# Hybrid state-space and stick-breaking attention trunk with two gated feed-forward layers

A Trainium2 kernel in Tile, and a series of changes to it. Each change is traced through the code, then its result is given.

The residual stream `h` stays in SBUF as 16 column blocks of 272 tokens, and most weights stream in through `load` on the sync queue. `halves` splits each weight tile into F32R high and low parts, and `mac` accumulates three products per K-tile in one PSUM bank. The state-space layer runs eight head groups: `ssd_project` computes gates and convolutions, while a generator `ssd_scan` per group is advanced step by step through `pump`, so that its work is interleaved with projections. It scans three token blocks of 128, 128 and 16 rows, with decays read back from the DRAM tile `cumD`. A feed-forward layer, stick-breaking attention and a second feed-forward layer follow; the semaphores and slot waits come from the dependencies recorded per tile in program order.

## The inputs

The reference program's inputs, by name, type and shape:

~~~text
x: float32 [1, 256, 2048]
meta_tokens: float32 [16, 2048]
norm_mix: float32 [2, 2048]
norm_ffn: float32 [2, 2048]
ssd_in_proj: float32 [1, 2048, 10304]
ssd_conv_w: float32 [1, 4, 6144]
ssd_conv_b: float32 [1, 6144]
ssd_dt_bias: float32 [1, 64]
ssd_a_log: float32 [1, 64]
ssd_d: float32 [1, 64]
ssd_norm: float32 [1, 4096]
ssd_out_proj: float32 [1, 4096, 2048]
kv_norm: float32 [2048]
w_kv: float32 [2048, 4096]
sb_w_q: float32 [1, 2048, 2048]
sb_w_o: float32 [1, 2048, 2048]
ffn_gate_up: float32 [2, 2048, 11264]
ffn_down: float32 [2, 5632, 2048]
final_norm: float32 [2048]
~~~

## The kernel

This version passes the check below.

~~~python
from contextlib import ExitStack
import concourse.bass as bass
import concourse.tile as tile
from concourse import mybir
F32 = mybir.dt.float32
F32R = mybir.dt.float32r
AF = mybir.ActivationFunctionType
ALU = mybir.AluOpType
PSUM = bass.MemoryType.PSUM
DRAM = bass.MemoryType.DRAM
P = 128
D = 2048
KD = D // P
SEQ = 256
META = 16
T = SEQ + META
G = 8
HPG = 8
HD = 64
NH = G * HPG
DI = 4096
GT = DI // G // P
FF = 5632
KF = FF // P
CONV = 4
EPS = 1e-6
WC = 8
LC = 8
BLK = [(0, 128), (128, 256), (256, 272)]
QRY = [(0, 128), (128, 272), (256, 272)]
OQ = 128
SCALE = 128 ** -0.5
NEG = -1e30
FILLERS = 4
WAKE = 10
RAW = 5
def trunk(tc, a, out):
    nc = tc.nc
    V, S, PE = nc.vector, nc.scalar, nc.tensor
    with tc.tile_pool(name="const", bufs=1) as cp, \
            tc.tile_pool(name="up", bufs=1) as upool, \
            tc.tile_pool(name="wt", bufs=1) as wp, \
            tc.tile_pool(name="st", bufs=2) as sp, \
            tc.tile_pool(name="dram", bufs=1, space=DRAM) as dp, \
            tc.tile_pool(name="pp", bufs=4, space=PSUM) as pp, \
            tc.tile_pool(name="pr", bufs=1, space=PSUM) as prp:
        cp.tile([P, 8], F32, name="fill")
        h = cp.tile([P, KD, T], F32, name="h")
        gam = cp.tile([P, 6, KD], F32, name="gam")
        nc.sync.dma_start(gam, a["gam"])
        cw = cp.tile([P, CONV + 1, 48], F32, name="cw")
        gd = cp.tile([P, 2, 32], F32, name="gd")
        hd = cp.tile([NH, 2], F32, name="hd")
        ones = cp.tile([P, P], F32, name="ones")
        V.memset(ones, 1.0)
        epst = cp.tile([P, 1], F32, name="epst")
        V.memset(epst, EPS)
        warm = cp.tile([P, 1], F32, name="warm")
        S.activation(warm, epst, AF.Identity)
        ident = cp.tile([P, P], F32, name="ident")
        nc.gpsimd.memset(ident, 0.0)
        nc.gpsimd.affine_select(out=ident, in_=ident, compare_op=ALU.not_equal, fill=1.0,
                                base=0, pattern=[[-1, P]], channel_multiplier=1)
        causal = cp.tile([P, T - OQ], F32, name="causal")
        nc.gpsimd.memset(causal, 1.0)
        nc.gpsimd.affine_select(out=causal, in_=causal, compare_op=ALU.is_ge, fill=0.0,
                                base=0, pattern=[[1, T - OQ]], channel_multiplier=-1)
        sel = cp.tile([P, P], F32, name="sel")
        nc.gpsimd.memset(sel, 1.0)
        nc.gpsimd.affine_select(out=sel, in_=sel, compare_op=ALU.is_ge, fill=0.0,
                                base=-(P - 1), pattern=[[0, P]], channel_multiplier=1)
        uid = [0]
        def nm(s):
            uid[0] += 1
            return f"{s}_{uid[0]}"
        def load(src, k0, n, m=P):
            raw = wp.tile([P, LC, P], F32, tag="raw", name=nm("raw"), bufs=RAW)
            b0 = k0 // LC * LC
            b1 = min(b0 + LC, src.shape[0] // (P * m))
            piece = src[b0 * P * m:b1 * P * m].rearrange("(p k c) -> p k c", p=P, c=m)
            nc.sync.dma_start(raw[:, :n, :m], piece[:, k0 - b0:k0 - b0 + n, :])
            return raw
        def halves(raw, n, m=P):
            hi = wp.tile([P, WC, P], F32R, tag="hi", name=nm("hi"), bufs=5)
            S.copy(hi[:, :n, :m], raw[:, :n, :m])
            lo = wp.tile([P, WC, P], F32R, tag="lo", name=nm("lo"), bufs=4)
            V.tensor_tensor(out=lo[:, :n, :m], in0=raw[:, :n, :m],
                            in1=hi[:, :n, :m].bitcast(F32), op=ALU.subtract)
            return hi, lo
        def mac(ps, hi, lo, j, x, k, first, last, m=P):
            n = x.shape[-1]
            wh, wl, xh, xl = hi[:, j, :m], lo[:, j, :m], x[:, k, 0, :], x[:, k, 1, :]
            PE.matmul(ps[:, :n], wh, xh, start=first, stop=False)
            PE.matmul(ps[:, :n], wh, xl, start=False, stop=False)
            PE.matmul(ps[:, :n], wl, xh, start=False, stop=last)
        def project(src, x, m=P, o=None, then=None):
            K = x.shape[1]
            if o is None:
                o = pp.tile([P, 512], F32, tag="pp", name=nm("pp"))
            o = o[:m]
            for k0 in range(0, K, WC):
                c = min(WC, K - k0)
                if k0 % LC == 0:
                    raw = load(src, k0, min(LC, K - k0), m)
                hi, lo = halves(raw[:, k0 % LC:], c, m)
                for j in range(c):
                    mac(o, hi, lo, j, x, k0 + j, k0 + j == 0, k0 + j == K - 1, m)
                if k0 == 0 and then:
                    then()
            return o
        def project_block(srcs, x, then=None):
            K = x.shape[1]
            pss = [pp.tile([P, 512], F32, tag="pp", name=nm("pp")) for _ in srcs]
            for k0 in range(0, K, WC):
                c = min(WC, K - k0)
                for ps, src in zip(pss, srcs):
                    hi, lo = halves(load(src, k0, c), c)
                    for j in range(c):
                        mac(ps, hi, lo, j, x, k0 + j, k0 + j == 0, k0 + j == K - 1)
                    pump()
                if k0 == 0 and then:
                    then()
            return pss
        def times(dst, ps, r):
            V.tensor_tensor(out=dst, in0=ps[:, :r.shape[-1]], in1=r, op=ALU.mult)
        def residual(hm, ps):
            V.tensor_tensor(out=hm, in0=ps[:, :hm.shape[-1]], in1=hm, op=ALU.add)
        def split_scaled(dst, k, src, gcol):
            S.activation(dst[:, k, 0, :], src, AF.Identity, scale=gcol)
            V.scalar_tensor_tensor(out=dst[:, k, 1, :], in0=src, scalar=gcol,
                                   in1=dst[:, k, 0, :].bitcast(F32),
                                   op0=ALU.mult, op1=ALU.subtract)
        def sumsq(acc, src, first):
            n = src.shape[-1]
            if first:
                S.activation(acc, src, AF.Square)
            else:
                sq = sp.tile([P, T], F32, tag="sq", name=nm("sq"))
                S.activation(sq[:, :n], src, AF.Square)
                V.tensor_tensor(out=acc, in0=acc, in1=sq[:, :n], op=ALU.add)
        def rstd(dst, acc, width, more=()):
            n = acc.shape[-1]
            ps = prp.tile([P, 512], F32, tag="pr", name=nm("pr"))
            parts = [acc, *more]
            for i, part in enumerate(parts):
                PE.matmul(ps[:, :n], ones, part, start=i == 0, stop=i == len(parts) - 1)
            sd = sp.tile([P, T], F32, tag="ms", name=nm("sd"), bufs=1)[:, :n]
            S.activation(sd, ps[:, :n], AF.Sqrt, bias=epst, scale=1.0 / width)
            V.reciprocal(dst, sd)
        side = []
        def pump(steps=1):
            while side and steps:
                if next(side[0], True):
                    side.pop(0)
                steps -= 1
        rB = cp.tile([P, T], F32, name="rB")
        acc = cp.tile([P, T], F32, name="acc")
        u = upool.tile([P, KD, 2, T], F32R, tag="u", name="u0")
        first = [pp.tile([P, 512], F32, tag="pp", name=nm("pp")) for _ in range(GT)]
        wake = prp.tile([P, 512], F32, tag="pr", name="wake")
        for i in range(WAKE):
            PE.matmul(wake[:, :P], ones, ones, start=True, stop=True)
        k = 0
        for c in (1, 1, 2, 2, 2, 2, 2, 2, 2):
            nc.sync.dma_start(h[:, k:k + c, :], a["hT"][:, k:k + c, :])
            raw = wp.tile([P, LC, P], F32, tag="raw", name=nm("raw"), bufs=RAW)
            r4 = raw[:, :GT * c].rearrange("p (m k) c -> p m k c", m=GT)
            b0 = k // LC * LC
            piece = a["w_in"][32:32 + GT, b0 * P * P:(b0 + LC) * P * P].rearrange("m (p k c) -> p m k c", p=P, c=P)
            nc.sync.dma_start(r4, piece[:, :, k - b0:k - b0 + c, :])
            if k == 8:
                nc.sync.dma_start(cw, a["conv"])
                nc.sync.dma_start(gd, a["gd"])
                nc.sync.dma_start(hd, a["hd"])
            for i in range(k, k + c):
                split_scaled(u, i, h[:, i, :], gam[:, 0, i:i + 1])
            hi, lo = halves(raw, GT * c)
            for m in range(GT):
                for i in range(c):
                    mac(first[m], hi, lo, c * m + i, u, k + i, k + i == 0, k + i == KD - 1)
            for i in range(k, k + c):
                sumsq(acc, h[:, i, :], i == 0)
            k += c
        with tc.tile_pool(name="ssd0", bufs=1) as q0, \
                tc.tile_pool(name="ptr", bufs=1, space=PSUM) as ptp, \
                tc.tile_pool(name="py", bufs=2, space=PSUM) as pyp, \
                ExitStack() as ctx:
            xins = []
            for i in range(4):
                xi = q0.tile([P, T + CONV - 1], F32, name=f"xin{i}")
                V.memset(xi[:, :CONV - 1], 0.0)
                xins.append(xi)
            cumD = dp.tile([NH, T], F32, name="cumD")
            cumT = q0.tile([P, 3, NH], F32, name="cumT")
            dtT = q0.tile([P, 3, NH], F32, name="dtT")
            wT = q0.tile([P, NH], F32, name="wT")
            ybuf = [q0.tile([P, 2 * GT, 2, T], F32R, name=f"y{i}") for i in range(2)]
            with tc.tile_pool(name="dtp", bufs=1) as dq:
                psd = project(a["w_dt"], u, m=NH, o=ptp.tile([P, 512], F32, tag="pt", name=nm("pt")),
                              then=lambda: rstd(rB, acc, D))[:, :T]
                for j in range(GT):
                    V.tensor_tensor(out=xins[j][:, CONV - 1:], in0=first[j][:, :T], in1=rB, op=ALU.mult)
                v = dq.tile([NH, T], F32, name="v")
                V.tensor_tensor(out=v, in0=psd, in1=rB[:NH], op=ALU.mult)
                V.tensor_scalar(v, v, hd[:, 0:1], None, ALU.add)
                e = dq.tile([NH, T], F32, name="e")
                S.activation(e, v, AF.Abs)
                S.activation(e, e, AF.Exp, scale=-1.0)
                den = dq.tile([NH, T], F32, name="den")
                V.tensor_scalar(den, e, 2.0, None, ALU.add)
                V.reciprocal(den, den)
                V.tensor_tensor(out=e, in0=e, in1=den, op=ALU.mult)
                s2 = dq.tile([NH, T], F32, name="s2")
                V.tensor_tensor(out=s2, in0=e, in1=e, op=ALU.mult)
                V.tensor_scalar(den, s2, 1.0 / 17.0, None, ALU.mult)
                for c in (15, 13, 11, 9, 7, 5, 3):
                    V.scalar_tensor_tensor(out=den, in0=den, scalar=1.0 / c, in1=s2,
                                           op0=ALU.add, op1=ALU.mult)
                V.scalar_tensor_tensor(out=den, in0=den, scalar=1.0, in1=e,
                                       op0=ALU.add, op1=ALU.mult)
                V.tensor_scalar(v, v, 0.0, None, ALU.max)
                dt = dq.tile([NH, T], F32, name="dt")
                V.scalar_tensor_tensor(out=dt, in0=den, scalar=2.0, in1=v,
                                       op0=ALU.mult, op1=ALU.add)
                na = dq.tile([NH, 1], F32, name="na")
                S.activation(na, hd[:, 1:2], AF.Exp)
                da = dq.tile([NH, T], F32, name="da")
                V.tensor_scalar(da, dt, na, -1.0, ALU.mult, ALU.mult)
                cum = dq.tile([NH, T], F32, name="cum")
                one = dq.tile([NH, T - OQ], F32, name="one")
                V.memset(one, 1.0)
                for b0, b1 in ((0, OQ), (OQ, T)):
                    V.tensor_tensor_scan(cum[:, b0:b1], one[:, :b1 - b0], da[:, b0:b1],
                                         0.0, ALU.mult, ALU.add)
                nc.sync.dma_start(cumD, cum)
                early = {}
                for ct in (32, 40):
                    early[ct] = project(a["w_in"][32 + ct], u, o=pyp.tile([P, 512], F32, tag="py", name=nm("pe")))
                pt = ptp.tile([P, 512], F32, tag="pt", name=nm("pt"))
                for b, (b0, b1) in enumerate(BLK):
                    n = b1 - b0
                    PE.transpose(pt[:n, b * NH:(b + 1) * NH], cum[:, b0:b1], ident[:NH, :NH])
                    PE.transpose(pt[:n, (3 + b) * NH:(4 + b) * NH], dt[:, b0:b1], ident[:NH, :NH])
                for b, (b0, b1) in enumerate(BLK):
                    n = b1 - b0
                    V.tensor_copy(cumT[:n, b, :], pt[:n, b * NH:(b + 1) * NH])
                    V.tensor_copy(dtT[:n, b, :], pt[:n, (3 + b) * NH:(4 + b) * NH])
                pl = prp.tile([P, 512], F32, tag="pr", name=nm("pl"))
                PE.matmul(pl[:, :NH], sel, cumT[:, 0, :], start=True, stop=True)
                V.tensor_tensor(out=wT, in0=pl[:, :NH], in1=cumT[:, 0, :], op=ALU.subtract)
                S.activation(wT, wT, AF.Exp)
                V.tensor_tensor(out=wT, in0=wT, in1=dtT[:, 0, :], op=ALU.mult)
            q1 = ctx.enter_context(tc.tile_pool(name="ssd1", bufs=1))
            q2 = ctx.enter_context(tc.tile_pool(name="ssd2", bufs=2))
            cnt = [0]
            def conv_tile(ct, dst):
                xi = xins[cnt[0] % 4]
                cnt[0] += 1
                if cnt[0] > GT:
                    ps = early.pop(ct, None)
                    times(xi[:, CONV - 1:], project(a["w_in"][32 + ct], u) if ps is None else ps, rB)
                ca = q2.tile([P, T], F32, tag="ca", name=nm("ca"))
                S.activation(ca, xi[:, 0:T], AF.Identity, scale=cw[:, 0, ct:ct + 1],
                             bias=cw[:, CONV, ct:ct + 1])
                for i in range(1, CONV):
                    V.scalar_tensor_tensor(out=ca, in0=xi[:, i:i + T], scalar=cw[:, i, ct:ct + 1],
                                           in1=ca, op0=ALU.mult, op1=ALU.add)
                S.activation(dst, ca, AF.Silu)
            def ssd_project(g):
                xc = q2.tile([P, GT, T], F32, tag="xc", name=nm("xc"))
                if g == 0:
                    for j in range(GT):
                        conv_tile(j, xc[:, j, :])
                bc = q2.tile([P, 2, T], F32, tag="bc", name=nm("bc"))
                zs = q2.tile([P, GT, T], F32, tag="zs", name=nm("zs"))
                def gate_tile(j):
                    zt = q2.tile([P, T], F32, tag="zt", name=nm("zt"))
                    times(zt, project(a["w_in"][GT * g + j], u), rB)
                    S.activation(zs[:, j, :], zt, AF.Silu)
                    pump()
                convs = [(32 + g, bc[:, 0, :]), (40 + g, bc[:, 1, :])]
                if g > 0:
                    convs += [(GT * g + j, xc[:, j, :]) for j in range(GT)]
                for j in range(max(GT, len(convs))):
                    if j < len(convs):
                        conv_tile(*convs[j])
                        pump()
                    if j < GT:
                        gate_tile(j)
                side.append(ssd_scan(g, bc, xc, zs))
            def head_bcast(t, n, g):
                return t[:n, HPG * g:HPG * (g + 1)].unsqueeze(2).to_broadcast([n, HPG, HD])
            def ssd_scan(g, bc, xc, zs):
                gh = slice(HPG * g, HPG * (g + 1))
                xd, gm = [None] * 3, [None] * 3
                def transposed(b):
                    b0, b1 = BLK[b]
                    n = b1 - b0
                    pt = ptp.tile([P, 512], F32, tag="pt", name=nm("pt"))
                    for j in range(GT):
                        PE.transpose(pt[:n, j * P:(j + 1) * P], xc[:, j, b0:b1], ident)
                    return pt[:n].rearrange("p (h d) -> p h d", d=HD)
                def scaled(ph, t, n, tag):
                    x = q1.tile([P, HPG, HD], F32, tag=tag, name=nm("x"))
                    V.tensor_tensor(out=x[:n], in0=ph, in1=head_bcast(t, n, g), op=ALU.mult)
                    return x
                def load_decay(b):
                    (b0, b1), (c0, c1) = BLK[b], QRY[b]
                    n = b1 - b0
                    et = q2.tile([P, HPG, c1 - c0], F32, tag=f"et{b // 2}", name=nm("et"), bufs=3 - b // 2)
                    nc.sync.dma_start(et[:n], cumD[gh, c0:c1].partition_broadcast(n))
                    gm[b] = et
                def fall(b):
                    for i in range(HPG):
                        c = HPG * g + i
                        S.activation(gm[b][:, i, :], gm[b][:, i, :], AF.Relu, scale=-1.0, bias=cumT[:, b, c:c + 1])
                def mix(b):
                    n = BLK[b][1] - BLK[b][0]
                    V.tensor_tensor(out=gm[b][:n], in0=gm[b][:n],
                                    in1=cbd[b].unsqueeze(1).to_broadcast(list(gm[b][:n].shape)), op=ALU.mult)
                for b in range(3):
                    load_decay(b)
                ef = q2.tile([P, GT, T - OQ], F32, tag="ef", name=nm("ef"))
                cv = cumD[gh, OQ:].rearrange("(j i) q -> i j q", i=2)
                for i in range(2):
                    nc.sync.dma_start(ef[i * HD:(i + 1) * HD], cv[i].partition_broadcast(HD))
                pc = pyp.tile([P, 512], F32, tag="py", name=nm("pc"))
                PE.matmul(pc[:, 0:272], bc[:, 0, 0:128], bc[:, 1, :], start=True, stop=True)
                PE.matmul(pc[:, 272:416], bc[:, 0, 128:256], bc[:, 1, 128:], start=True, stop=True)
                PE.matmul(pc[:16, 416:432], bc[:, 0, 256:], bc[:, 1, 256:], start=True, stop=True)
                ph = transposed(0)
                cb = q2.tile([P, 432], F32, tag="cb", name=nm("cb"))
                V.tensor_tensor(out=cb[:, 0:128], in0=pc[:, 0:128], in1=causal[:, :128], op=ALU.mult)
                V.tensor_tensor(out=cb[:, 272:416], in0=pc[:, 272:416], in1=causal, op=ALU.mult)
                V.tensor_tensor(out=cb[:16, 416:432], in0=pc[:16, 416:432], in1=causal[:16, :16], op=ALU.mult)
                S.copy(cb[:, 128:272], pc[:, 128:272])
                cbd = [cb[:, 0:128], cb[:, 272:416], cb[:16, 416:432]]
                fall(0)
                yield
                xd[0] = scaled(ph, dtT[:, 0], P, "xd0")
                xw = scaled(ph, wT, P, "xw")
                fall(1)
                e2 = gm[2][:META]
                V.tensor_tensor(out=e2, in0=e2, in1=cumT[:META, 2, gh].unsqueeze(2).to_broadcast(list(e2.shape)),
                                op=ALU.subtract)
                V.tensor_scalar(e2, e2, 0.0, None, ALU.min)
                yield
                ph = transposed(1)
                xd[1] = scaled(ph, dtT[:, 1], P, "xd1")
                S.activation(gm[0], gm[0], AF.Exp, scale=-1.0)
                S.activation(gm[1], gm[1], AF.Exp, scale=-1.0)
                S.activation(e2, e2, AF.Exp)
                S.activation(ef, ef, AF.Exp)
                yield
                ph = transposed(2)
                xd[2] = scaled(ph, dtT[:, 2], META, "xd2")
                mix(0)
                yield
                mix(1)
                mix(2)
                yield
                ga = sp.tile([P, T], F32, tag="ga", name=nm("ga"))
                for j in range(GT):
                    py = pyp.tile([P, 512], F32, tag="py", name=nm("py"))
                    hp = slice(2 * j, 2 * j + 2)
                    for i in range(2):
                        for b, (c0, c1) in enumerate(QRY):
                            n = BLK[b][1] - BLK[b][0]
                            PE.matmul(py[i * HD:(i + 1) * HD, c0:c1], xd[b][:n, 2 * j + i, :],
                                      gm[b][:n, 2 * j + i, :], start=b < 2, stop=b != 1)
                    PE.matmul(py[:, T:T + T - OQ], xw[:, hp, :], cb[:, OQ:T], start=True, stop=True)
                    V.tensor_tensor(out=ef[:, j, :], in0=py[:, T:T + T - OQ], in1=ef[:, j, :], op=ALU.mult)
                    yt = q2.tile([P, T], F32, tag="yt", name=nm("yt"))
                    c = GT * g + j
                    V.scalar_tensor_tensor(out=yt, in0=xc[:, j, :], scalar=gd[:, 0, c:c + 1], in1=py[:, :T],
                                           op0=ALU.mult, op1=ALU.add)
                    V.tensor_tensor(out=yt[:, OQ:], in0=yt[:, OQ:], in1=ef[:, j, :], op=ALU.add)
                    V.tensor_tensor(out=zs[:, j, :], in0=yt, in1=zs[:, j, :], op=ALU.mult)
                    sumsq(ga, zs[:, j, :], j == 0)
                    yield
                rg = sp.tile([P, T], F32, tag="rg", name=nm("rg"))
                rstd(rg, ga, DI // G)
                yield
                yb = ybuf[g // 2 % 2][:, g % 2 * GT:(g % 2 + 1) * GT]
                for j in range(GT):
                    c = GT * g + j
                    V.scalar_tensor_tensor(out=zs[:, j, :], in0=zs[:, j, :], scalar=gd[:, 1, c:c + 1], in1=rg,
                                           op0=ALU.mult, op1=ALU.mult)
                    S.copy(yb[:, j, 0, :], zs[:, j, :])
                    V.tensor_tensor(out=yb[:, j, 1, :], in0=zs[:, j, :], in1=yb[:, j, 0, :].bitcast(F32),
                                    op=ALU.subtract)
            def out_project(g0, u_next):
                last = u_next is not None
                def finish(m, ps):
                    residual(h[:, m, :], ps)
                    if last:
                        split_scaled(u_next, m, h[:, m, :], gam[:, 2, m:m + 1])
                        sumsq(acc, h[:, m, :], m == 0)
                for m in range(KD):
                    src = a["w_out"][m, GT * g0 * P * P:GT * (g0 + 2) * P * P]
                    finish(m, project(src, ybuf[g0 // 2 % 2]))
                    if m % 2 or g0 == 4:
                        pump()
            for g in range(G):
                ssd_project(g)
                if g in (3, 5):
                    out_project(g - 3, None)
            out_project(4, None)
            pump(100)
            u = upool.tile([P, KD, 2, T], F32R, tag="u", name="u1")
            out_project(6, u)
        def ffn(layer, u, t0, finish):
            n = T - t0
            with tc.tile_pool(name=f"ffn{layer}", bufs=1) as fp, \
                    tc.tile_pool(name=f"fft{layer}", bufs=2) as ft:
                hid = fp.tile([P, KF, 2, n], F32R, name=f"hid{layer}")
                gu, dn = a["w_gu"][layer], a["w_down"][layer]
                r = rB[:, t0:]
                pre = project_block([gu[0], gu[KF], gu[1], gu[KF + 1]], u,
                                    lambda: rstd(r, acc[:, t0:], D))
                for m in range(KF):
                    gt = ft.tile([P, n], F32, tag="gt", name=nm("gt"))
                    times(gt, pre.pop(0) if pre else project(gu[m], u), r)
                    S.activation(gt, gt, AF.Silu)
                    ut = ft.tile([P, n], F32, tag="ut", name=nm("ut"))
                    times(ut, pre.pop(0) if pre else project(gu[KF + m], u), r)
                    V.tensor_tensor(out=ut, in0=ut, in1=gt, op=ALU.mult)
                    S.copy(hid[:, m, 0, :], ut)
                    V.tensor_tensor(out=hid[:, m, 1, :], in0=ut, in1=hid[:, m, 0, :].bitcast(F32),
                                    op=ALU.subtract)
                for i, ps in enumerate(project_block([dn[m] for m in range(FILLERS)], hid)):
                    finish(i, ps)
                for m in range(FILLERS, KD):
                    finish(m, project(dn[m], hid))
        ukv = [None]
        def finish0(m, ps):
            if m == 0:
                ukv[0] = upool.tile([P, KD, 2, T], F32R, tag="u", name="ukv")
            residual(h[:, m, :], ps)
            split_scaled(ukv[0], m, h[:, m, :], gam[:, 4, m:m + 1])
            sumsq(acc, h[:, m, :], m == 0)
        ffn(0, u, 0, finish0)
        ukv = ukv[0]
        with tc.tile_pool(name="att1", bufs=1) as b1p, \
                tc.tile_pool(name="att2", bufs=2) as b2p, \
                tc.tile_pool(name="psa", bufs=3, space=PSUM) as pap:
            uq = b1p.tile([P, KD, 2, SEQ], F32R, name="uq")
            for k in range(KD):
                split_scaled(uq, k, h[:, k, META:], gam[:, 1, k:k + 1])
            ob = b1p.tile([P, KD, 2, SEQ], F32R, name="ob")
            L0, L1 = META + 128, T
            W = L0 + L1
            mask = b1p.tile([P, W], F32, name="mask")
            nc.gpsimd.memset(mask, 0.0)
            for c0, c1, base in ((0, L0, META), (L0, W, META + 128)):
                nc.gpsimd.affine_select(out=mask[:, c0:c1], in_=mask[:, c0:c1], compare_op=ALU.is_gt,
                                        fill=NEG, base=base, pattern=[[-1, c1 - c0]], channel_multiplier=1)
            reset = b1p.tile([P, W], F32, name="reset")
            nc.gpsimd.memset(reset, 0.0)
            nc.gpsimd.memset(reset[:, L0 - 1:L0], 1.0)
            def attend(m, kT, vT, qT):
                pt = pap.tile([P, 512], F32, tag="at", name=nm("pt"))
                PE.transpose(pt[:META, 0:128], vT[:, 0:META], ident)
                PE.transpose(pt[:, 128:256], vT[:, META:META + 128], ident)
                PE.transpose(pt[:, 256:384], vT[:, META + 128:], ident)
                va = b2p.tile([META, P], F32, tag="va", name=nm("va"))
                vb = b2p.tile([P, 2, P], F32, tag="vb", name=nm("vb"))
                S.copy(va, pt[:META, 0:128])
                S.copy(vb, pt[:, 128:384].rearrange("p (b d) -> p b d", b=2))
                yield
                psc = pap.tile([P, 512], F32, tag="at", name=nm("psc"))
                PE.matmul(psc[:, :L0], qT[:, 0:128], kT[:, :L0], start=True, stop=True)
                PE.matmul(psc[:, L0:W], qT[:, 128:256], kT, start=True, stop=True)
                sc = b2p.tile([P, W], F32, tag="sc", name=nm("sc"))
                V.tensor_tensor(out=sc, in0=psc[:, :W], in1=mask, op=ALU.add)
                kp = b2p.tile([P, W], F32, tag="kp", name=nm("kp"))
                S.activation(kp, sc, AF.Sigmoid, scale=-SCALE)
                S.activation(sc, sc, AF.Sigmoid, scale=SCALE)
                tl = b2p.tile([P, W], F32, tag="tl", name=nm("tl"))
                n = W - 1
                V.tensor_tensor_scan(tl[:, n - 1::-1], kp[:, n:0:-1], reset[:, n - 1::-1],
                                     1.0, ALU.mult, ALU.max)
                V.tensor_tensor(out=sc[:, :n], in0=sc[:, :n], in1=tl[:, :n], op=ALU.mult)
                yield
                pa = pap.tile([P, 512], F32, tag="at", name=nm("pa"))
                pb = pap.tile([P, 512], F32, tag="at", name=nm("pb"))
                PE.transpose(pa[:META, 0:128], sc[:, 0:META], ident)
                PE.transpose(pa[:META, 128:256], sc[:, L0:L0 + META], ident)
                PE.transpose(pb[:, 0:128], sc[:, META:L0], ident)
                PE.transpose(pb[:, 128:256], sc[:, L0 + META:L0 + META + 128], ident)
                PE.transpose(pb[:, 256:384], sc[:, L0 + META + 128:W], ident)
                aa = b2p.tile([META, SEQ], F32, tag="aa", name=nm("aa"))
                ab = b2p.tile([P, 384], F32, tag="ab", name=nm("ab"))
                S.copy(aa, pa[:META, :SEQ])
                S.copy(ab, pb[:, :384])
                yield
                po = pap.tile([P, 512], F32, tag="at", name=nm("po"))
                PE.matmul(po[:, :SEQ], va, aa, start=True, stop=False)
                PE.matmul(po[:, :SEQ], vb[:, 0, :], ab[:, 0:256], start=False, stop=False)
                PE.matmul(po[:, 128:SEQ], vb[:, 1, :], ab[:, 256:384], start=False, stop=True)
                S.copy(ob[:, m, 0, :], po[:, :SEQ])
                V.tensor_tensor(out=ob[:, m, 1, :], in0=po[:, :SEQ], in1=ob[:, m, 0, :].bitcast(F32),
                                op=ALU.subtract)
            heads = []
            pre = project_block([a["w_kv"][0], a["w_kv"][KD]], ukv, lambda: rstd(rB, acc, D))
            for m in range(KD):
                kT = b2p.tile([P, T], F32, tag="kT", name=nm("kT"))
                times(kT, pre.pop(0) if pre else project(a["w_kv"][m], ukv), rB)
                if m >= 2:
                    next(heads[m - 2], None)
                vT = b2p.tile([P, T], F32, tag="vT", name=nm("vT"))
                times(vT, pre.pop(0) if pre else project(a["w_kv"][KD + m], ukv), rB)
                if m >= 1:
                    next(heads[m - 1])
                qT = b2p.tile([P, SEQ], F32, tag="qT", name=nm("qT"))
                times(qT, project(a["w_q"][m], uq), rB[:, META:])
                if m >= 1:
                    next(heads[m - 1])
                heads.append(attend(m, kT, vT, qT))
                next(heads[m])
            side.extend(heads[-2:])
            u = upool.tile([P, KD, 2, SEQ], F32R, tag="u", name="u2")
            def finish_o(m, ps):
                hm = h[:, m, META:]
                residual(hm, ps)
                split_scaled(u, m, hm, gam[:, 3, m:m + 1])
                sumsq(acc[:, META:], hm, m == 0)
            for i, ps in enumerate(project_block([a["w_o"][m] for m in range(FILLERS)], ob)):
                finish_o(i, ps)
            for m in range(FILLERS, KD):
                finish_o(m, project(a["w_o"][m], ob))
        sqz = cp.tile([P, SEQ], F32, name="sqz")
        def finish1(m, ps):
            hm = h[:, m, META:]
            residual(hm, ps)
            if m < KD - 1:
                sumsq(acc[:, META:], hm, m == 0)
            else:
                S.activation(sqz, hm, AF.Square)
            S.activation(hm, hm, AF.Identity, scale=gam[:, 5, m:m + 1])
            if m == KD - 2:
                S.activation(warm, acc[:, META:META + 1], AF.Sqrt)
        ffn(1, u, META, finish1)
        rstd(rB[:, META:], acc[:, META:], D, [sqz])
        for m in range(0, KD, 4):
            hm = h[:, m:m + 4, META:]
            V.tensor_tensor(out=hm, in0=hm, in1=rB[:, META:].unsqueeze(1).to_broadcast([P, 4, SEQ]), op=ALU.mult)
            nc.sync.dma_start(out[:, m:m + 4, :], hm)
def tiled(np, w, width=P):
    k, m = w.shape
    t = w.reshape(k // P, P, m // width, width).transpose(2, 1, 0, 3)
    runs = [t[:, :, b:b + LC].reshape(m // width, -1) for b in range(0, k // P, LC)]
    return np.concatenate(runs, axis=1)
def columns(np, v):
    return v.reshape(-1, P).T
def arrange(inputs):
    import numpy as np
    i = {n: np.asarray(v) for n, v in inputs.items()}
    hT = np.concatenate([i["meta_tokens"], i["x"][0]], axis=0).T
    w_in = i["ssd_in_proj"][0]
    main = 2 * DI + 2 * G * P
    gammas = [i["norm_mix"][0], i["norm_mix"][1], i["norm_ffn"][0], i["norm_ffn"][1],
              i["kv_norm"], i["final_norm"]]
    conv = [i["ssd_conv_w"][0][t] for t in range(CONV)] + [i["ssd_conv_b"][0]]
    arrays = {
        "hT": hT.reshape(KD, P, T).transpose(1, 0, 2),
        "gam": np.stack([columns(np, g) for g in gammas], axis=1),
        "conv": np.stack([columns(np, c) for c in conv], axis=1),
        "gd": np.stack([columns(np, np.repeat(i["ssd_d"][0], HD)), columns(np, i["ssd_norm"][0])], axis=1),
        "hd": np.stack([i["ssd_dt_bias"][0], i["ssd_a_log"][0]], axis=1),
        "w_dt": tiled(np, w_in[:, main:], NH)[0],
        "w_in": tiled(np, w_in[:, :main]),
        "w_out": tiled(np, i["ssd_out_proj"][0]),
        "w_kv": tiled(np, i["w_kv"]),
        "w_q": tiled(np, i["sb_w_q"][0]),
        "w_o": tiled(np, i["sb_w_o"][0]),
        "w_gu": np.stack([tiled(np, i["ffn_gate_up"][l]) for l in range(2)]),
        "w_down": np.stack([tiled(np, i["ffn_down"][l]) for l in range(2)]),
    }
    return {n: np.ascontiguousarray(v) for n, v in arrays.items()}
def build(shapes):
    import concourse.bacc as bacc
    nc = bacc.Bacc("TRN2", target_bir_lowering=False, num_devices=1, dynamic_dma_scratch_size=1024)
    a = {n: nc.dram_tensor(n, s, F32, kind="ExternalInput").ap() for n, s in shapes.items()}
    out = nc.dram_tensor("out", (P, KD, SEQ), F32, kind="ExternalOutput").ap()
    with tile.TileContext(nc) as tc:
        trunk(tc, a, out)
    return nc
def kernel(**inputs):
    import numpy as np
    from concourse.bass_utils import run_bass_kernel_spmd
    arrays = arrange(inputs)
    nc = build({n: v.shape for n, v in arrays.items()})
    r = run_bass_kernel_spmd(nc, [arrays], core_ids=[0])
    got = r.results[0]["out"]
    return np.ascontiguousarray(got.transpose(1, 0, 2).reshape(D, SEQ).T)[None]
~~~

## The check

Each version is built for the chip and then run in the instruction-level simulator with its race detector on. The run must end, and the outputs must be finite and agree with the reference within bounds. A version can fail by a data race (a PSUM bank conflict among them), a semaphore race, a deadlock, NaN or inf, wrong values, a read of memory that it has not written, or a refusal by the build. The simulator fills memory that was never written with NaN and refuses most reads of bytes that still belong to an earlier tile. Tile gives a tile its slot at its first write; tiles of one tag take their slots in the order in which the code first writes them, while other ready work may be reordered; a deadlock over slots is found when the kernel is built.

## Change 1, to the kernel above

~~~diff
--- before.py
+++ after.py
@@ -253,6 +253,10 @@
             q1 = ctx.enter_context(tc.tile_pool(name="ssd1", bufs=1))
             q2 = ctx.enter_context(tc.tile_pool(name="ssd2", bufs=2))
             cnt = [0]
+            xlast = q1.tile([P, HPG, HD], F32, name="xlast")
+            elast = [q1.tile([P, HPG, META], F32, name=f"elast{i}") for i in range(2)]
+            for z in (xlast, *elast):
+                nc.gpsimd.memset(z, 0.0)
             def conv_tile(ct, dst):
                 xi = xins[cnt[0] % 4]
                 cnt[0] += 1
@@ -307,7 +311,7 @@
                 def load_decay(b):
                     (b0, b1), (c0, c1) = BLK[b], QRY[b]
                     n = b1 - b0
-                    et = q2.tile([P, HPG, c1 - c0], F32, tag=f"et{b // 2}", name=nm("et"), bufs=3 - b // 2)
+                    et = elast[g % 2] if n < P else q2.tile([P, HPG, c1 - c0], F32, tag="et", name=nm("et"), bufs=3)
                     nc.sync.dma_start(et[:n], cumD[gh, c0:c1].partition_broadcast(n))
                     gm[b] = et
                 def fall(b):
@@ -363,11 +367,10 @@
                 for j in range(GT):
                     py = pyp.tile([P, 512], F32, tag="py", name=nm("py"))
                     hp = slice(2 * j, 2 * j + 2)
-                    for i in range(2):
-                        for b, (c0, c1) in enumerate(QRY):
-                            n = BLK[b][1] - BLK[b][0]
-                            PE.matmul(py[i * HD:(i + 1) * HD, c0:c1], xd[b][:n, 2 * j + i, :],
-                                      gm[b][:n, 2 * j + i, :], start=b < 2, stop=b != 1)
+                    for b, (c0, c1) in enumerate(QRY):
+                        for i in range(2):
+                            PE.matmul(py[i * HD:(i + 1) * HD, c0:c1], xd[b][:, 2 * j + i, :],
+                                      gm[b][:, 2 * j + i, :], start=b < 2, stop=b != 1)
                     PE.matmul(py[:, T:T + T - OQ], xw[:, hp, :], cb[:, OQ:T], start=True, stop=True)
                     V.tensor_tensor(out=ef[:, j, :], in0=py[:, T:T + T - OQ], in1=ef[:, j, :], op=ALU.mult)
                     yt = q2.tile([P, T], F32, tag="yt", name=nm("yt"))
~~~

The change adds zeroed tiles xlast and elast, takes the last block's decay tile from elast, and makes the py matmuls contract all 128 partitions of xd[b] and gm[b] with the block loop outermost. Two things are to be checked: whether every partition of xd[2] that the matmuls read has been written, and whether the rows of elast past META hold zeros in every group.

`scaled` still takes `x = q1.tile([P, HPG, HD], F32, tag=tag, name=nm("x"))`, 128 partitions, and its only write is `out=x[:n]`. `BLK[2]` is (256, 272), and the call is `xd[2] = scaled(ph, dtT[:, 2], META, "xd2")`, so n is 16 and rows 0 to 15 are written. `xlast` is zeroed, but `scaled` never returns it. The new matmuls take `xd[b][:, 2 * j + i, :]`, all 128 partitions. In group 0, at j = 0, the two b = 0 and two b = 1 matmuls read full tiles. The b = 2, i = 0 matmul then reads rows 16 to 127 of `xd[2]`, 112 rows that nothing wrote for this tile.

`elast` is zeroed whole. Afterwards the DMA writes `et[:n]` with n = 16, the Vector and Scalar steps use `gm[2][:META]`, and `mix(2)` writes `gm[b][:n]`. Its rows past 15 hold zeros in every group. Those zeros cancel only finite values: a NaN in the unwritten rows would spread into columns 256 to 272 of `py`. The read of `xd[2]` is illegal.

Verdict: it reads memory that it has not written, or goes out of bounds.

Result: the version read memory that it had not written, or went out of bounds.

~~~text
RuntimeError: Attempt to read data for sbuf tensor x_159_1360 (id: 177) accessed memory that's partially uninitialized
~~~

## Change 2, to the kernel above

This one passes the check and is taken as given; a later change starts from it.

~~~diff
--- before.py
+++ after.py
@@ -44,7 +44,6 @@
             tc.tile_pool(name="dram", bufs=1, space=DRAM) as dp, \
             tc.tile_pool(name="pp", bufs=4, space=PSUM) as pp, \
             tc.tile_pool(name="pr", bufs=1, space=PSUM) as prp:
-        cp.tile([P, 8], F32, name="fill")
         h = cp.tile([P, KD, T], F32, name="h")
         gam = cp.tile([P, 6, KD], F32, name="gam")
         nc.sync.dma_start(gam, a["gam"])
~~~

## Change 3, to the kernel above

~~~diff
--- before.py
+++ after.py
@@ -253,6 +253,10 @@
             q1 = ctx.enter_context(tc.tile_pool(name="ssd1", bufs=1))
             q2 = ctx.enter_context(tc.tile_pool(name="ssd2", bufs=2))
             cnt = [0]
+            xlast = q1.tile([P, HPG, HD], F32, name="xlast")
+            elast = [q1.tile([P, HPG, META], F32, name=f"elast{i}") for i in range(2)]
+            for z in (xlast, *elast):
+                nc.gpsimd.memset(z, 0.0)
             def conv_tile(ct, dst):
                 xi = xins[cnt[0] % 4]
                 cnt[0] += 1
@@ -301,7 +305,7 @@
                         PE.transpose(pt[:n, j * P:(j + 1) * P], xc[:, j, b0:b1], ident)
                     return pt[:n].rearrange("p (h d) -> p h d", d=HD)
                 def scaled(ph, t, n, tag):
-                    x = q1.tile([P, HPG, HD], F32, tag=tag, name=nm("x"))
+                    x = xlast if n < P else q1.tile([P, HPG, HD], F32, tag=tag, name=nm("x"))
                     V.tensor_tensor(out=x[:n], in0=ph, in1=head_bcast(t, n, g), op=ALU.mult)
                     return x
                 def load_decay(b):
~~~

The change adds zeroed tiles xlast and elast in ssd1 and makes scaled write the short block into xlast instead of a fresh q1 tile. Two things are to be checked: whether each group's write of xlast comes after the previous group's matmuls have read it, and whether the added tiles fit in SBUF beside the other pools open there.

For the short block n = 16 < P, so `V.tensor_tensor(out=x[:n], ...)` writes rows 0 to 15 of the single `xlast`. Its readers are the b = 2 matmuls, which take `xd[b][:n, 2 * j + i, :]`, eight per group. `pump` advances only `side[0]` and pops it once the generator is exhausted, so group g + 1 issues its write after all eight reads of group g. The framework records that write-after-read on the tile and makes the Vector write wait. The memset is ordered before the first write in the same way, and rows past 15 are not read.

`xlast` takes 8 × 64 × 4 = 2,048 bytes per partition and the two `elast` tiles 512 each, while the `xd2` slot of 2,048 disappears. `ssd1` becomes 9,216 bytes. Beside it stand const 24,448, up 34,816, wt 57,344, st 7,616, ssd0 41,088 and ssd2 51,200; `dtp` has closed. The sum is 225,728. The Trainium skill's SBUF page gives 224 KiB, and less the 1,024 of `dynamic_dma_scratch_size` about 228,200 remain. The tiles fit.

Verdict: it passes the check.

Result: the version passed the check.

## Change 4, on top of change 3

~~~diff
--- before.py
+++ after.py
@@ -311,7 +311,7 @@
                 def load_decay(b):
                     (b0, b1), (c0, c1) = BLK[b], QRY[b]
                     n = b1 - b0
-                    et = q2.tile([P, HPG, c1 - c0], F32, tag=f"et{b // 2}", name=nm("et"), bufs=3 - b // 2)
+                    et = elast[g % 2] if n < P else q2.tile([P, HPG, c1 - c0], F32, tag="et", name=nm("et"), bufs=3)
                     nc.sync.dma_start(et[:n], cumD[gh, c0:c1].partition_broadcast(n))
                     gm[b] = et
                 def fall(b):
@@ -367,11 +367,10 @@
                 for j in range(GT):
                     py = pyp.tile([P, 512], F32, tag="py", name=nm("py"))
                     hp = slice(2 * j, 2 * j + 2)
-                    for i in range(2):
-                        for b, (c0, c1) in enumerate(QRY):
-                            n = BLK[b][1] - BLK[b][0]
-                            PE.matmul(py[i * HD:(i + 1) * HD, c0:c1], xd[b][:n, 2 * j + i, :],
-                                      gm[b][:n, 2 * j + i, :], start=b < 2, stop=b != 1)
+                    for b, (c0, c1) in enumerate(QRY):
+                        for i in range(2):
+                            PE.matmul(py[i * HD:(i + 1) * HD, c0:c1], xd[b][:, 2 * j + i, :],
+                                      gm[b][:, 2 * j + i, :], start=b < 2, stop=b != 1)
                     PE.matmul(py[:, T:T + T - OQ], xw[:, hp, :], cb[:, OQ:T], start=True, stop=True)
                     V.tensor_tensor(out=ef[:, j, :], in0=py[:, T:T + T - OQ], in1=ef[:, j, :], op=ALU.mult)
                     yt = q2.tile([P, T], F32, tag="yt", name=nm("yt"))
~~~

The change places the last block's decay in elast[g % 2], and makes the py matmuls contract all 128 partitions with the block loop outermost. Two things are to be checked: whether rows META to P of xlast and elast are zero whenever the matmuls read them, and whether the start flags in the new order keep the sums already in each half of py.

`nc.gpsimd.memset(z, 0.0)` covers all 128 rows of `xlast` and both `elast` tiles. Later writers stay in rows 0 to 15: `scaled` writes `x[:n]`, the decay DMA writes `et[:n]`, the subtract, minimum and `Exp` act on `e2 = gm[2][:META]`, and `mix(2)` writes `gm[b][:n]`. `fall` is called for blocks 0 and 1 alone. Recorded dependencies order the memset before these writes and the writes before the matmuls. Rows 16 to 127 therefore contribute 0 × 0. For b = 0 and 1, n is 128, so those tiles are written in full.

Half i = 0 of `py` is partitions 0 to 63, quadrants 0 and 1; half i = 1 is quadrants 2 and 3. The Trainium skill's PSUM page says a start clears written-bits, not data, over the bank in the quadrants written. So neither half's start touches the other. Within a half, b = 1 starts at columns 128 to 272 and leaves the data of 0 to 128; b = 2 has start False and adds onto 256 to 272, whose bits b = 1 set. The sums survive.

Verdict: it passes the check.

Result: the version passed the check.

## Change 5, on top of change 3

~~~diff
--- before.py
+++ after.py
@@ -305,7 +305,7 @@
                         PE.transpose(pt[:n, j * P:(j + 1) * P], xc[:, j, b0:b1], ident)
                     return pt[:n].rearrange("p (h d) -> p h d", d=HD)
                 def scaled(ph, t, n, tag):
-                    x = xlast if n < P else q1.tile([P, HPG, HD], F32, tag=tag, name=nm("x"))
+                    x = q1.tile([P, HPG, HD], F32, tag=tag, name=nm("x"))
                     V.tensor_tensor(out=x[:n], in0=ph, in1=head_bcast(t, n, g), op=ALU.mult)
                     return x
                 def load_decay(b):
~~~

The change makes scaled allocate a q1 tile for every block again, leaving xlast and elast zeroed but without other users. Two things are to be checked: whether the matmuls read only those rows of xd[2] that scaled writes, and whether the xd2 tile fits in SBUF together with xlast and elast.

`scaled(ph, dtT[:, 2], META, "xd2")` allocates a 128-row tile and writes `x[:n]` with n = 16. The matmul loop of the version it starts from computes `n = BLK[b][1] - BLK[b][0]`, which is 272 - 256 = 16 for b = 2, and passes `xd[b][:n, 2 * j + i, :]` with `gm[b][:n, 2 * j + i, :]`. Both operands stop at row 15, so every row read was written. The tag `xd2` has one slot; the next group's tile takes it only after these matmuls release it.

`ssd1` now holds `xd0`, `xd1`, `xd2`, `xw` and `xlast` at 8 × 64 × 4 = 2,048 bytes per partition, plus two `elast` tiles of 512: 11,264 in all. The other open pools are const 24,448, up 34,816, wt 57,344, st 7,616, ssd0 41,088 and ssd2 51,200, which makes 227,776. Each partition holds 224 KiB, 229,376 bytes; `dynamic_dma_scratch_size=1024` leaves about 228,200. The set fits with about 400 bytes spare.

Verdict: it passes the check.

Result: the version passed the check.

## Change 6, on top of change 2

~~~diff
--- before.py
+++ after.py
@@ -86,13 +86,20 @@
             V.tensor_tensor(out=lo[:, :n, :m], in0=raw[:, :n, :m],
                             in1=hi[:, :n, :m].bitcast(F32), op=ALU.subtract)
             return hi, lo
-        def mac(ps, hi, lo, j, x, k, first, last, m=P):
+        def mac(ps, hi, lo, j, x, k, first, last, m=P, wide=True):
             n = x.shape[-1]
             wh, wl, xh, xl = hi[:, j, :m], lo[:, j, :m], x[:, k, 0, :], x[:, k, 1, :]
-            PE.matmul(ps[:, :n], wh, xh, start=first, stop=False)
-            PE.matmul(ps[:, :n], wh, xl, start=False, stop=False)
-            PE.matmul(ps[:, :n], wl, xh, start=False, stop=last)
-        def project(src, x, m=P, o=None, then=None):
+            if wide and 2 * n <= 512:
+                if not last:
+                    PE.matmul(ps[:, :2 * n], wh, x[:, k], start=first, stop=False)
+                PE.matmul(ps[:, :n], wl, xh, start=False, stop=False)
+                if last:
+                    PE.matmul(ps[:, :2 * n], wh, x[:, k], start=first, stop=True)
+            else:
+                PE.matmul(ps[:, :n], wh, xh, start=first, stop=False)
+                PE.matmul(ps[:, :n], wh, xl, start=False, stop=False)
+                PE.matmul(ps[:, :n], wl, xh, start=False, stop=last)
+        def project(src, x, m=P, o=None, then=None, wide=True):
             K = x.shape[1]
             if o is None:
                 o = pp.tile([P, 512], F32, tag="pp", name=nm("pp"))
@@ -103,7 +110,7 @@
                     raw = load(src, k0, min(LC, K - k0), m)
                 hi, lo = halves(raw[:, k0 % LC:], c, m)
                 for j in range(c):
-                    mac(o, hi, lo, j, x, k0 + j, k0 + j == 0, k0 + j == K - 1, m)
+                    mac(o, hi, lo, j, x, k0 + j, k0 + j == 0, k0 + j == K - 1, m, wide)
                 if k0 == 0 and then:
                     then()
             return o
@@ -121,9 +128,19 @@
                     then()
             return pss
         def times(dst, ps, r):
-            V.tensor_tensor(out=dst, in0=ps[:, :r.shape[-1]], in1=r, op=ALU.mult)
-        def residual(hm, ps):
-            V.tensor_tensor(out=hm, in0=ps[:, :hm.shape[-1]], in1=hm, op=ALU.add)
+            n = r.shape[-1]
+            if 2 * n <= 512:
+                half = sp.tile([P, SEQ], F32, tag="half", name=nm("half"))
+                S.copy(half, ps[:, n:2 * n])
+                V.tensor_tensor(out=dst, in0=ps[:, :n], in1=half, op=ALU.add)
+                V.tensor_tensor(out=dst, in0=dst, in1=r, op=ALU.mult)
+            else:
+                V.tensor_tensor(out=dst, in0=ps[:, :n], in1=r, op=ALU.mult)
+        def residual(hm, ps, wide=True):
+            n = hm.shape[-1]
+            V.tensor_tensor(out=hm, in0=ps[:, :n], in1=hm, op=ALU.add)
+            if wide and 2 * n <= 512:
+                V.tensor_tensor(out=hm, in0=ps[:, n:2 * n], in1=hm, op=ALU.add)
         def split_scaled(dst, k, src, gcol):
             S.activation(dst[:, k, 0, :], src, AF.Identity, scale=gcol)
             V.scalar_tensor_tensor(out=dst[:, k, 1, :], in0=src, scalar=gcol,
@@ -430,7 +447,7 @@
                 for i, ps in enumerate(project_block([dn[m] for m in range(FILLERS)], hid)):
                     finish(i, ps)
                 for m in range(FILLERS, KD):
-                    finish(m, project(dn[m], hid))
+                    finish(m, project(dn[m], hid, wide=layer == 0 or m < KD - 1))
         ukv = [None]
         def finish0(m, ps):
             if m == 0:
@@ -531,7 +548,7 @@
         sqz = cp.tile([P, SEQ], F32, name="sqz")
         def finish1(m, ps):
             hm = h[:, m, META:]
-            residual(hm, ps)
+            residual(hm, ps, m < KD - 1)
             if m < KD - 1:
                 sumsq(acc[:, META:], hm, m == 0)
             else:
~~~

The change makes mac multiply wh by both halves of x in one matmul where 2 * n fits 512 columns, and makes times and residual add the two column halves. Two things are to be checked: whether every wide PSUM tile has its second half added by its consumer, the m == KD - 1 tile included, and whether mac's start flags clear both halves before accumulation.

The wide branch needs `2 * n <= 512`, so it serves n = 256: `uq`, `ob`, the last `u`, and `hid` of layer 1. With n = 272 the product is 544 and the narrow branch runs. A wide tile holds wh·xh + wl·xh in columns 0 to 255 and wh·xl in 256 to 511. `times` with `rB[:, META:]`, or with layer 1's `r`, copies the upper half to `half` and adds it. `residual` adds it in `finish_o` and, for m < 15, in `finish1`. At m = 15 `project` gets wide False, all three products land in columns 0 to 255, and `residual(hm, ps, m < KD - 1)` reads just those.

K is 16 or 44 for these operands, so k = 0 is never the last step. Its first matmul writes all 512 columns with start True. The Trainium skill's PSUM page says this clears the whole 2 KiB bank's bits and overwrites; every later matmul has start False and adds. `half` costs 2 × 1,024 bytes, bringing the fullest phase, the ssd pools, to 226,720 of about 228,200.

Verdict: it passes the check.

Result: the version passed the check.
